# A change to a kernel

A Trainium2 kernel in Tile. Each change is traced through the code before it is run; then its result is given, and at the end why.

## The inputs

From the reference program:

~~~python
D_MODEL = 2048
BATCH = 1
SEQ = 256
DEPTH = 2
HEAD_DIM = 128
N_HEADS_BRANCH = 4
BRANCH_WIDTH = N_HEADS_BRANCH * HEAD_DIM
N_BRANCHES = 4
MIX_WIDTH = N_BRANCHES * BRANCH_WIDTH
MLA_Q_RANK = 384
MLA_KV_RANK = 256
MLA_NOPE = 128
MLA_ROPE = 64
MLA_V = 128
ROPE_THETA = 10000.0
DILATED_PATTERNS = ((128, 1), (512, 4), (2048, 16))
IDX_HEADS = 16
IDX_DIM = 64
TOPK_MAX = 256
DIFF_QK_DIM = HEAD_DIM // 2
REL_BUCKETS = 32
REL_MAX_DIST = 2048
N_BIAS_HEADS = 3 * N_HEADS_BRANCH
Q_BLOCK = 128
NORM_EPS = 1e-6
NEG_INF = -1e30
IN_SPLITS = (
    ("a_cq", MLA_Q_RANK), ("a_ckv", MLA_KV_RANK), ("a_krope", MLA_ROPE),
    ("b_q", BRANCH_WIDTH), ("b_k", BRANCH_WIDTH), ("b_v", BRANCH_WIDTH),
    ("c_q", BRANCH_WIDTH), ("c_k", BRANCH_WIDTH), ("c_v", BRANCH_WIDTH),
    ("c_qidx", IDX_HEADS * IDX_DIM), ("c_kidx", IDX_DIM), ("c_widx", IDX_HEADS),
    ("d_q", BRANCH_WIDTH), ("d_k", BRANCH_WIDTH), ("d_v", BRANCH_WIDTH),
    ("gate", MIX_WIDTH),
)
def setup_inputs(seed: int = 0) -> dict:
    key = jax.random.key(seed)
    ks = jax.random.split(key, 20)
    f32 = jnp.float32
    def nrm(k, shape, s):
        return jax.random.normal(k, shape, f32) * s
    def gain(k, shape):
        return 1.0 + 0.05 * jax.random.normal(k, shape, f32)
    return {
        "x": nrm(ks[0], (BATCH, SEQ, D_MODEL), 1.0),
        "c": nrm(ks[1], (BATCH, D_MODEL), 1.0),
        "w_ada": nrm(ks[2], (DEPTH, D_MODEL, 3 * D_MODEL), 0.5 * D_MODEL ** -0.5),
        "b_ada": nrm(ks[3], (DEPTH, 3 * D_MODEL), 0.02),
        "g_pre": gain(ks[4], (DEPTH, D_MODEL)),
        "g_post": gain(ks[5], (DEPTH, D_MODEL)),
        "w_in": nrm(ks[6], (DEPTH, D_MODEL, IN_WIDTH), D_MODEL ** -0.5),
        "g_q_a": gain(ks[7], (DEPTH, MLA_Q_RANK)),
        "w_uq_a": nrm(ks[8], (DEPTH, MLA_Q_RANK, N_HEADS_BRANCH * (MLA_NOPE + MLA_ROPE)), MLA_Q_RANK ** -0.5),
        "g_kv_a": gain(ks[9], (DEPTH, MLA_KV_RANK)),
        "w_ukv_a": nrm(ks[10], (DEPTH, MLA_KV_RANK, N_HEADS_BRANCH * (MLA_NOPE + MLA_V)), MLA_KV_RANK ** -0.5),
        "lam_q1": nrm(ks[11], (DEPTH, DIFF_QK_DIM), 0.1),
        "lam_k1": nrm(ks[12], (DEPTH, DIFF_QK_DIM), 0.1),
        "lam_q2": nrm(ks[13], (DEPTH, DIFF_QK_DIM), 0.1),
        "lam_k2": nrm(ks[14], (DEPTH, DIFF_QK_DIM), 0.1),
        "g_sub_d": gain(ks[15], (DEPTH, HEAD_DIM)),
        "w_out": nrm(ks[16], (DEPTH, MIX_WIDTH, D_MODEL), MIX_WIDTH ** -0.5),
        "rel_bias": nrm(ks[17], (REL_BUCKETS, N_BIAS_HEADS), 0.5),
    }
def setup_inputs(seed=0):
    import zlib
    import numpy as np
    out = dict(_drawn_inputs(seed))
    spreads = {}
    factors = {'g_q_a': 8.0,
     'g_kv_a': 6.258,
     'lam_q1': 3.455,
     'lam_k1': 3.439,
     'lam_q2': 4.1,
     'lam_k2': 4.663,
     'g_sub_d': 3.466}
    for name, (base, spread) in spreads.items():
        noise = np.random.default_rng([zlib.crc32(name.encode()), seed]).standard_normal(out[name].shape)
        drawn = base * np.exp(spread * noise) if base else spread * noise
        out[name] = __import__('jax').numpy.asarray(drawn.astype(out[name].dtype))
    for name, factor in factors.items():
        out[name] = (out[name] * factor).astype(out[name].dtype)
    return out
~~~

## The kernel

This version passes the check below. Parts that the changes do not touch are left out, as marked.

~~~python
import math
from contextlib import ExitStack, nullcontext
import concourse.bass as bass
import concourse.tile as tile
from concourse import mybir
from concourse._compat import with_exitstack
F32 = mybir.dt.float32
F32R = mybir.dt.float32r
AF = mybir.ActivationFunctionType
ALU = mybir.AluOpType
AX = mybir.AxisListType
P = 128
D = 2048
S = 256
T = S // P
KT = D // P
KQ = 4
NL = 2
NH = 4
EPS = 1e-6
NEG = -1e30
MARK = -3e38
QR = 384
GW0 = QR + 16
GW1 = 384
(IDX0, IDX1, B_Q, B_K, B_V, C_Q, C_K, C_V, D_Q, D_K, D_V, GATE) = range(12)
LAT_Q, LAT_KV = -2, -1
C_ID, C_COS, C_SIN, C_MASK, C_HOT, C_ADD, C_END = (0, 128, 384, 640, 896, 1280, 1664)
PACE = {"open": 0, "phase1": 1.75, "phase": 1.7, "last": 1.25, "gate0": 1.5, "gate1": 1.5, "gate2": 1.5, "gate3": 1.75, "d": 1, "out": 1.5, "next": 1}
PRIO = {"b": 0, "a": 50, "c": 50, "d": 0}
ORDER = ["X1ca2x03", "Xcax1203"]
LEAD = "bd"
EXTRA = 2
PACK = [0, 1]
PHASES = [[[0], [1], [2, 3], [4, 5], [6, 7]], [[0, 1, 2, 3], [4, 5, 6, 7]]]
UPTO = [[None, None, (0, 3), (0, 5), (0, 7)], [None, (1, 7)]]
HEAD = 4
K2 = KT // 2
NORM_ACT = 1
LATE = 10
OWN3 = 1
UNITS_OF = 12
SM_PAR, SM_LAM, SM_END = 16, 196, 708
N_PAR = 90
@with_exitstack
def trunk(ctx: ExitStack, tc: tile.TileContext, a):
    nc = tc.nc
    pool = lambda name, bufs=1, **kw: ctx.enter_context(tc.tile_pool(name=name, bufs=bufs, **kw))
# ... lines 49 to 51 left out
    lay = pool("lay")
    qkv = pool("qkv", 2)
    work = pool("work", 4)
    small = pool("small", 4)
# ... lines 56 to 59 left out
    psa = pool("psa", 3, space=bass.MemoryType.PSUM)
    psd = pool("psd", 1, space=bass.MemoryType.PSUM)
    cst = const.tile([P, C_HOT], F32, name="cst")
    sml = const.tile([P, SM_LAM], F32, name="sml")
    nc.sync.dma_start(sml, a["small"][:, 0:SM_LAM])
    c_sb = sml[:, 0:KT]
    xt = [big.tile([P, 4, S], F32, name=f"big{q}") for q in range(KQ)]
# ... lines 67 to 69 left out
    ident = cst[:, C_ID:C_ID + P]
    mhalf = const.tile([P, 8], F32, name="mhalf")
    nc.vector.memset(mhalf, -0.5)
    ones = const.tile([P, P], F32, name="ones")
    nc.vector.memset(ones, 1.0)
    def rsqrt_mean(out, ssq, n, w):
        ms = small.tile([P, 8], F32, name="ms")
        done = nc.vector.tensor_scalar(ms[:, :w], ssq, 1.0 / n, EPS, op0=ALU.mult, op1=ALU.add)
        nc.gpsimd.tensor_tensor(out, ms[:, :w], mhalf[:, :w], op=ALU.pow)
        return done.ins
    sc = const.tile([P, KT], F32, name="sc")
    crep = lay.tile([P, 12 * S], F32, name="strip")[:, 0:32 * KT].rearrange("p (k r) -> p k r", r=32)
    nc.scalar.activation(sc, c_sb, AF.Tanh, scale=0.5)
# ... lines 83 to 85 left out
    scb = const.tile([P, D], F32, name="scb")
    def make_row():
        row = a["c_row"]
        nc.gpsimd.dma_start(scb, bass.AP(tensor=row.tensor, offset=row.offset, ap=[[0, P], [1, D]]))
        for q in range(4):
            v = scb[:, 512 * q:512 * (q + 1)]
            th = work.tile([P, 512], F32, name="wk")
            nc.scalar.activation(th, v, AF.Tanh, scale=0.5)
            nc.vector.scalar_tensor_tensor(v, th, 1.0, v, op0=ALU.add, op1=ALU.mult)
    class Ada:
        def __init__(self):
            self.todo, self.loaded = [], []
            self.ps = self.part = None
            self.due = 0.0
            self.pace = 0
            self.behind = None
        def load(self):
            li, u, n = self.todo.pop(0)
            w = rawp.tile([P, 1024], F32, name="raw")
            nc.sync.dma_start(w, a["w_ada"][UNITS_OF * li + u - 2, n])
            self.loaded.append((li, u, n, w))
        def sum(self):
            while self.loaded:
                li, u, n, w = self.loaded.pop(0)
                if n == 0:
                    self.part = small.tile([P, 8], F32, name="part")
                with tc.issue_after(self.behind):
                    nc.vector.scalar_tensor_tensor(w, w, 0.5, scb[:, 1024 * (n % 2):1024 * (n % 2 + 1)],
                                                   op0=ALU.mult, op1=ALU.mult, accum_out=self.part[:, n:n + 1])
                if n == 7:
                    self.finish(layers[li], li, u)
        def columns(self, lhs, w, last, n):
            for q in range(4):
                nc.tensor.matmul(self.ps[32 * q:32 * q + 32, 0:n], lhs, w[:, n * q:n * (q + 1)],
                                 start=not self.started, stop=last, tile_position=(0, 32 * q))
            self.started = True
        def opening(self, L, k2):
            for c in range(K2):
                yield
                if c == 0:
                    self.ps, self.started = psd.tile([P, 512], F32, name="ada_ps"), False
                w = rawp.tile([P, 1024], F32, name="raw")
# ... lines 128 to 130 left out
            sb = work.tile([P, 512], F32, name="wk")
# ... lines 132 to 135 left out
        def modulation(self, L, k2, shift, scale):
            if k2 == 0:
                L.shift = lay.tile([P, KT], F32, name="shift", bufs=2)
                L.gain = lay.tile([P, KT], F32, name="gain", bufs=2)
            ks = slice(2 * k2, 2 * k2 + 2)
            nc.vector.tensor_add(L.shift[:, ks], shift, L.par[:, 2 * k2:2 * k2 + 2])
            g = L.gain[:, ks]
            nc.vector.scalar_tensor_tensor(g, scale, 1.0, L.par[:, 16 + 2 * k2:18 + 2 * k2],
                                           op0=ALU.add, op1=ALU.add)
            nc.vector.tensor_mul(g, g, L.par[:, 32 + 2 * k2:34 + 2 * k2])
        def finish(self, L, li, u):
            v = small.tile([P, 4], F32, name="parts")
# ... lines 148 to 150 left out
            else:
                h, j = (u - K2) // 2, (u - K2) % 2
                if j == 0:
                    self.gate = small.tile([P, 32], F32, name="gcol", bufs=1)
# ... lines 155 to 159 left out
                if j == 1:
                    turn = small.tile([P, 32], F32, name="grow", bufs=1)
                    nc.vector.transpose(turn, self.gate)
                    L.row[h] = row = dram.tile([8, 4, 32], F32, name=f"row{li}{h}")
                    for q in range(4):
                        nc.gpsimd.dma_start(row[:, q, :], turn[32 * q:32 * q + 8, :])
        def stage(self, name):
            self.pace = PACE[name]
        def add(self, li, u):
            self.todo += [(li, u, n) for n in range(8)]
        def run(self, pace):
            self.sum()
            self.due += pace
            while self.due >= 1 and self.todo and self.todo[0][:2] <= self.limit:
                self.due -= 1
                self.load()
        def until(self, li, u):
            self.sum()
            while self.todo and self.todo[0][:2] <= (li, u):
                self.load()
                if len(self.loaded) == 2:
                    self.sum()
            self.sum()
            self.due = 0.0
    ada = Ada()
    class Layer:
        def __init__(self):
            self.row = [None, None]
            self.xt = None
            self.mix = [None] * 4
        def mixed(self, g):
            if self.mix[g] is None:
                lead = "abcd".index(self.lead)
                self.mix[g] = big.tile([P, 4, S], F32, name=f"big{3 if g == lead else lead if g == 3 else g}")
            return self.mix[g]
        def cols(self, t, c, w):
            return self.x[t][c // 1024][:, c % 1024:c % 1024 + w]
    layers = [Layer() for _ in range(NL)]
    def load_small(li):
        L = layers[li]
        lam = work.tile([P, 4, 64], F32, name="wk")
# ... lines 201 to 203 left out
        sm = small.tile([P, 2], F32, name="lamsm")
        nc.vector.tensor_reduce(sm, pr, axis=AX.X, op=ALU.add)
        nc.scalar.activation(sm, sm, AF.Exp)
        L.lam = lay.tile([P, 1], F32, name="lamv", bufs=2)
# ... lines 208 to 210 left out
        L.gsub = lay.tile([P, 2], F32, name="gsub", bufs=2)
# ... lines 212 to 214 left out
    def make_strip():
        nonlocal strip
        strip = lay.tile([P, 12, S], F32, name="strip")
        hot = work.tile([P, 512], F32, name="wk")[0:32, 0:384]
        nc.gpsimd.dma_start(hot, a["cst"][0:32, C_HOT:C_ADD])
        addm = work.tile([P, 512], F32, name="wk")[0:12, 0:384]
        nc.gpsimd.dma_start(addm, a["cst"][0:12, C_ADD:C_END])
        rb = small.tile([32, 12], F32, name="rb", bufs=1)
        nc.gpsimd.dma_start(rb, a["rel_bias"])
        lp = psa.tile([P, 512], F32, name="att")[0:12, 0:384]
        nc.tensor.matmul(lp, rb, hot, start=True, stop=True)
        line = work.tile([P, 512], F32, name="wk")[0:12, 0:384]
        nc.vector.tensor_add(line, lp, addm)
        ld = dram.tile([12, 384], F32, name="line")
        nc.gpsimd.dma_start(ld, line)
        nc.gpsimd.dma_start(strip, bass.AP(tensor=ld.tensor, offset=ld.offset + 1, ap=[[1, P], [384, 12], [1, S]]))
    def strip_of(h0, nh, t):
        return strip[:, h0:h0 + nh, 0:P * (t + 1)][:, :, ::-1]
    def bank():
        return psm.tile([P, 512], F32, name="main")
    def split(src, w, to=None):
        hi, lo = to or (splp.tile([P, 1024], F32R, name=n)[:, :w] for n in ("whi", "wlo"))
        nc.scalar.copy(hi, src)
        ada.behind = nc.vector.tensor_sub(lo, src, hi).ins
        return hi, lo
    def weights(src, w, k2s, own=()):
        left = len(k2s)
        for k2 in k2s:
            raw = rawp.tile([P, 1024], F32, name="raw")[:, :2 * w]
            nc.sync.dma_start(raw, src[k2 // 2][:, 2 * w * (k2 % 2):2 * w * (k2 % 2 + 1)])
            hi, lo = (v.rearrange("p (a b) -> p a b", a=2) for v in split(raw, 2 * w, own[-left] if left <= len(own) else None))
            left -= 1
            for i in range(2):
                yield 2 * k2 + i, hi, lo, i
            if k2 % 2 or len(k2s) == 1:
                ada.run(ada.pace)
    def mm3(out, sh, sl, mh, ml, first, last):
        kw = dict(skip_group_check=True)
        nc.tensor.matmul(out, sh, mh, start=first, stop=False, **kw)
        nc.tensor.matmul(out, sh, ml, start=False, stop=False, **kw)
        nc.tensor.matmul(out, sl, mh, start=False, stop=last, **kw)
    class Act:
        def __init__(self):
            self.h = [hp.tile([P, 4, S], F32R, name=f"act_hi{q}") for q in range(KQ)]
            self.l = [hp.tile([P, 4, S], F32R, name=f"act_lo{q}") for q in range(KQ)]
        def at(self, kt, ts=slice(0, S)):
            return self.h[kt // 4][:, kt % 4, ts], self.l[kt // 4][:, kt % 4, ts]
    def tok_major(act, src, w, k2s, extra=0, ps=None, span=None, late=0, own=()):
        if ps is None:
            ps = [bank(), bank()]
        k0, k1 = span or (2 * k2s[0], 2 * k2s[-1] + 1)
        def tokens(t, kt, wh, wl, i):
            ah, al = act.at(kt, slice(t * P, (t + 1) * P))
            mm3(ps[t][:, 0:w], ah, al, wh[:, i, 0:w], wl[:, i, 0:w], kt == k0, kt == k1)
        held = []
        for n, (kt, wh, wl, i) in enumerate(weights(src, w + extra, k2s, own)):
            if n >= KT - late:
                held.append((kt, wh, wl, i))
                tokens(0, *held[-1])
                continue
            for t in range(T):
                tokens(t, kt, wh, wl, i)
            if extra:
                mm3(ps[0][0:extra, 256:512], wh[:, i, w:w + extra], wl[:, i, w:w + extra],
                    *act.at(kt), False, kt == k1)
        for x in held:
            tokens(1, *x)
        return ps
    def feat_major(act, src, k2s):
        ps = [bank(), bank()]
        k0, k1 = 2 * k2s[0], 2 * k2s[-1] + 1
        for kt, wh, wl, i in weights(src, 512, k2s):
            for m in range(4):
                ms = slice(m * P, (m + 1) * P)
                mm3(ps[m // 2][:, m % 2 * S:(m % 2 + 1) * S], wh[:, i, ms], wl[:, i, ms], *act.at(kt), kt == k0 and m % 2 == 0, kt == k1)
        return ps
    def latent(L, g, k2s, **kw):
        if g == LAT_Q:
            return tok_major(L.act, a["w_g0"][L.li], GW0, k2s, **kw)
        return tok_major(L.act, a["w_g1"][L.li], 256, k2s, GW1 - 256, **kw)
    def project(L, g, k2s, old=None):
        if g in (LAT_Q, LAT_KV):
            ps = latent(L, g, k2s)
        elif g in (B_V, C_V, D_V):
            ps = tok_major(L.act, a["w_g"][L.li, g], 512, k2s)
        else:
            ps = feat_major(L.act, a["w_g"][L.li, g], k2s)
        put(L, g, ps, k2s[0] > 0, old)
    def put(L, g, ps, add, old=None):
        dst = L.dest[g]
        for t, w in enumerate({LAT_Q: (GW0, GW0), LAT_KV: (512, 256)}.get(g, (512, 512))):
            d = dst[t] if g == LAT_KV else dst[:, t, :]
            if add:
                nc.vector.tensor_add(d, d if old is None else old[:, t, :], ps[t][:, :w])
            else:
                nc.scalar.copy(d, ps[t][:, :w])
    def norm_rows_of_turned(L):
        acc = work.tile([P, 2, S], F32, name="on", bufs=1)
        for k2 in range(K2):
            sq = work.tile([P, 2, S], F32, name="wk") if k2 else acc
# ... lines 315 to 326 left out
    def rms_row(L, t, ss):
        rstd = small.tile([P, 1], F32, name="rstd")
        rsqrt_mean(rstd, ss, D, 1)
        row_of(L, t, rstd)
    def row_of(L, t, rstd):
        if t == 0:
            L.rrow = lay.tile([P, S], F32, name="rrow")
        dg = work.tile([P, 512], F32, name="wk")[:, 0:P]
        done = nc.vector.tensor_scalar(dg, ident, rstd, None, op0=ALU.mult)
        rp = bank()[:, 0:P]
        nc.tensor.matmul(rp, ones, dg, start=True, stop=True)
        nc.scalar.copy(L.rrow[:, t * P:(t + 1) * P], rp)
        return done.ins
    def turned(L, k2):
        tp = psa.tile([P, 2, S], F32, name="att")
        for t in range(T):
            for j in range(2):
                kt = 2 * k2 + j
                nc.tensor.transpose(tp[:, j, t * P:(t + 1) * P], L.cols(t, kt * P, P), ident)
        return tp
    def modulated(L, k2):
        if L.xt is not None:
            tp = L.xt[k2 // 2][:, 2 * (k2 % 2):2 * (k2 % 2) + 2, :]
        else:
            tp = L.tp.pop(0) if L.tp else turned(L, k2)
        full = work.tile([P, 2, S], F32, name="wk")
        for j in range(2):
            kt = 2 * k2 + j
            f, shift = full[:, j, :], L.shift[:, kt:kt + 1]
            hi, lo = L.act.at(kt)
            nc.vector.scalar_tensor_tensor(f, tp[:, j, :], L.gain[:, kt:kt + 1], L.rrow,
                                           op0=ALU.mult, op1=ALU.mult)
            nc.scalar.activation(hi, f, AF.Identity, bias=shift)
            done = nc.vector.scalar_tensor_tensor(lo, f, shift, hi, op0=ALU.add, op1=ALU.subtract)
        ada.behind = done.ins
    UNITS = ((0, (0, 1, 2, 3)), (1, (0, 1)), (1, (2, 3)))
    def scaled(out, src, by):
        if NORM_ACT:
            nc.scalar.activation(out, src, AF.Copy, scale=by)
        else:
            nc.vector.tensor_scalar(out, src, by, None, op0=ALU.mult)
    def exps(lg, nh, sw):
        mx = small.tile([P, 4], F32, name="mx", bufs=8)
        sm = small.tile([P, 4], F32, name="sm", bufs=8)
        nc.vector.tensor_reduce(mx[:, :nh], lg, axis=AX.X, op=ALU.max)
        nc.vector.tensor_scalar(mx[:, :nh], mx[:, :nh], -1.0, None, op0=ALU.mult)
        for i in range(nh):
            nc.scalar.activation(lg[:, i, :], lg[:, i, :], AF.Exp, bias=mx[:, i:i + 1],
                                 accum_out=sm[:, i:i + 1])
        return sm
    def transposed(pr):
        tp = psa.tile([P, 512], F32, name="att")
        for b in range(4):
            nc.tensor.transpose(tp[:, b * P:(b + 1) * P], pr[:, b * P:(b + 1) * P], ident)
        pt = work.tile([P, 512], F32, name="pt", bufs=2)
        nc.scalar.copy(pt, tp)
        return pt
    def attention(L, qk, v, scale, bias, base, gated=False):
        units = []
        for (t, heads), lgt in zip(UNITS, L.spare):
            nh, sw = len(heads), P * (t + 1)
            ps = psa.tile([P, 512], F32, name="att")
# ... lines 389 to 393 left out
        for t, heads, nh, sw, lgt, lg in units:
            sm = exps(lg, nh, sw)
            rc = small.tile([P, 4], F32, name="rc")
# ... lines 397 to 400 left out
            po = psa.tile([P, 512], F32, name="att")
# ... lines 402 to 412 left out
    def strip_bias(h0):
        def bias(t, heads):
            return strip_of(h0 + heads[0], len(heads), t)
        return bias
    def plain_qk(q, k):
        def qk(lv, t, heads, sw):
            for i, h in enumerate(heads):
                nc.tensor.matmul(lv[:, i, :], q[:, h, t * P:(t + 1) * P], k[:, h, 0:sw], start=True, stop=True)
        return qk
    def swapped(dst, src, n):
        for b in range(0, n, 32):
            nc.scalar.copy(dst[b:b + 32], src[b ^ 32:(b ^ 32) + 32])
    def rope(dsts, plain, swap, n):
        tmp = work.tile([P, 512], F32, name="wk")
        nc.vector.tensor_mul(tmp[:n, 0:256], swap, cst[:n, C_SIN:C_SIN + S])
        nc.vector.tensor_mul(tmp[:n, 256:512], plain, cst[:n, C_COS:C_COS + S])
        for dst in dsts:
            nc.vector.tensor_add(dst, tmp[:n, 0:256], tmp[:n, 256:512])
    def latents(L):
        L.lat = (qkv.tile([P, 5, S], F32R, name="lat_hi", bufs=1), qkv.tile([P, 5, S], F32R, name="lat_lo", bufs=1))
        L.kidx = qkv.tile([P, S], F32, name="kidx", bufs=1)
        L.wid = qkv.tile([P, T, 16], F32, name="wid", bufs=1)
        L.kr = qkv.tile([P, 2, S], F32, name="kr", bufs=1)
# ... lines 436 to 438 left out
        for src, w, k0, g0 in (((lq[:, 0, :], lq[:, 1, :]), QR, 0, 48), (lkv, 256, 3, 51)):
            n = w // P
            ss = small.tile([P, 2], F32, name="ss")
            rstd = small.tile([P, 2], F32, name="rstd")
            for t in range(T):
                jk = work.tile([P, 512], F32, name="wk")
                nc.scalar.activation(jk[:, :w], src[t][:, 0:w], AF.Square, accum_out=ss[:, t:t + 1])
            rsqrt_mean(rstd, ss, w, 2)
            for t in range(T):
                xt = work.tile([P, 512], F32, name="wk")
                nc.vector.tensor_scalar(xt[:, :w], src[t][:, 0:w], rstd[:, t:t + 1], None, op0=ALU.mult)
                tp = psa.tile([P, 512], F32, name="att")
# ... lines 451 to 460 left out
        if PACK[L.li]:
            kk = big.tile([P, 2, 512], F32R, name="big2")
# ... lines 463 to 465 left out
        sw = work.tile([P, 512], F32, name="wk")[0:64, 0:256]
        swapped(sw, e0, 64)
        rope((L.kr[0:64, 0, :], L.kr[64:P, 1, :]), e0[0:64, :], sw, 64)
    def branch_a(L, gated):
        (lh, ll), kr = L.lat, L.kr
        qn = qkv.tile([P, 4, S], F32, name="q")
        kn = qkv.tile([P, 4, S], F32, name="k")
        va = qkv.tile([P, T, 512], F32, name="v")
        qr = qkv.tile([P, 2, S], F32, name="qr", bufs=1)
        def up(src, w, n):
            raw = rawp.tile([P, 1024], F32, name="raw")[:, :w]
            nc.sync.dma_start(raw, src)
            return [v.rearrange("p (k c) -> p k c", k=n) for v in split(raw, w)]
        def feat(out, wh, wl, c, k0, n, first):
            for kt in range(n):
                mm3(out, wh[:, kt, c:c + P], wl[:, kt, c:c + P], lh[:, k0 + kt, :], ll[:, k0 + kt, :],
                    first and kt == 0, kt == n - 1)
        wh, wl = up(a["w_uq"][L.li, 0], 768, 3)
# ... lines 484 to 486 left out
        sw = work.tile([P, 2, S], F32, name="wk")
# ... lines 488 to 496 left out
        wh, wl = up(a["w_ukv"][L.li, 0], 1024, 2)
# ... lines 498 to 502 left out
        wh, wl = up(a["w_ukv"][L.li, 1], 1024, 2)
# ... lines 504 to 509 left out
        def qk(lv, t, heads, sw):
            for i, h in enumerate(heads):
                nc.tensor.matmul(lv[:, i, :], qn[:, h, t * P:(t + 1) * P], kn[:, h, 0:sw], start=True, stop=False)
                nc.tensor.matmul(lv[:, i, :], qr[:, h // 2, t * P:(t + 1) * P], kr[:, h % 2, 0:sw],
                                 start=False, stop=True)
        def bias(t, heads):
            return cst[:, C_MASK + P * (1 - t):C_MASK + S].unsqueeze(1).to_broadcast(
                [P, len(heads), P * (t + 1)])
        attention(L, qk, va, 192.0 ** -0.5, bias, 0, gated)
    def index_scores(L, g):
# ... lines 520 to 524 left out
        if PACK[L.li]:
            qp = big.tile([P, 2, 4, P], F32R, name="big3")
# ... lines 527 to 530 left out
        for t in range(T):
            sw = P * (t + 1)
            for jp in range(2):
                for r in range(2):
                    rs = slice(64 * r, 64 * r + 64)
                    dp = psa.tile([P, 512], F32, name="att")
# ... lines 537 to 543 left out
                    rl = work.tile([P, 512], F32, name="wk")
# ... lines 545 to 550 left out
    def index_select(L):
        for t in range(T):
            s = L.sc[t]
            for _ in range(S // 4 // 8):
                m8 = small.tile([P, 8], F32, name="m8")
                nc.vector.max(m8, s)
                nc.vector.match_replace(s, m8, s, MARK)
            nc.vector.tensor_scalar(s, s, -2e38, NEG, op0=ALU.is_gt, op1=ALU.mult)
            for h in range(NH):
                nc.gpsimd.tensor_add(L.cb[t][:, h, :], strip_of(4 + h, 1, t)[:, 0, :], s)
    def branch_d(L, gated):
        q, k, v = heads_of(L, (D_Q, D_K, D_V))
        units = []
        for n, (t, heads) in enumerate(UNITS):
            nh, sw = len(heads), P * (t + 1)
            lps = [psa.tile([P, 512], F32, name="att").rearrange("p (h s) -> p h s", h=nh) for _ in range(2)]
# ... lines 567 to 577 left out
        for t in range(T):
            on = work.tile([P, 512], F32, name="on", bufs=1)
            ssq = small.tile([P, 4], F32, name="dss")
            rst = small.tile([P, 4], F32, name="drs")
            r1s = small.tile([P, 4], F32, name="dr1")
            for tt, heads, nh, sw, e, lgs in units:
# ... lines 584 to 588 left out
                r2 = small.tile([P, 4], F32, name="rc")
                nc.vector.reciprocal(r2[:, :nh], sms[1][:, :nh])
                cf = small.tile([P, 4], F32, name="cf")
# ... lines 592 to 597 left out
                po = psa.tile([P, 512], F32, name="att")
# ... lines 599 to 606 left out
            jk = work.tile([P, 512], F32, name="wk")
# ... lines 608 to 614 left out
            tp = psa.tile([P, 512], F32, name="att")
# ... lines 616 to 623 left out
    QKV = {"b": (B_Q, B_K, B_V), "c": (C_Q, C_K, C_V), "d": (D_Q, D_K, D_V)}
    def buffers(L):
        acc = lay.tile([P, 2 * GW0 + 768], F32, name="lat_acc")
        idx = lay.tile([P, D], F32, name="idx")
        L.spare = [acc[:, 512 * j:512 * (j + 1)] for j in range(3)]
        L.spare4 = [idx[:, 512 * j:512 * (j + 1)] for j in range(4)] + L.spare[:2]
        idx = idx.rearrange("p (g t c) -> p g t c", g=2, t=2)
        L.dest = {LAT_Q: acc[:, 0:2 * GW0].rearrange("p (t c) -> p t c", t=2),
                  LAT_KV: (acc[:, 2 * GW0:2 * GW0 + 512], acc[:, 2 * GW0 + 512:]),
                  IDX0: idx[:, 0], IDX1: idx[:, 1]}
        cbuf = lay.tile([P, 1920], F32, name="cbuf")
        L.sc = [cbuf[:, 1536:1664], cbuf[:, 1664:1920]]
        L.cb = [cbuf[:, 0:512].rearrange("p (h s) -> p h s", h=NH),
                cbuf[:, 512:1536].rearrange("p (h s) -> p h s", h=NH)]
    def qkv_buffers(L, gs):
        for g, n in zip(gs, "qkv"):
            L.dest[g] = qkv.tile([P, 2, 512], F32, name=n)
    def heads_of(L, gs):
        q, k = (L.dest[g].rearrange("p t (a s) -> p (t a) s", a=2) for g in gs[:2])
        return q, k, L.dest[gs[2]]
    def after(L, g):
        if g == LAT_KV:
            latents(L)
        elif g == IDX0:
            index_scores(L, 0)
        elif g == IDX1:
            index_scores(L, 1)
            index_select(L)
        elif g == (B_V if L.lead == "b" else D_V):
            (branch_b if L.lead == "b" else branch_d)(L, False)
    def branch_b(L, gated):
        q, k, v = heads_of(L, (B_Q, B_K, B_V))
        attention(L, plain_qk(q, k), v, P ** -0.5, strip_bias(0), 1, gated)
    def branch_c(L, gated):
        q, k, v = heads_of(L, (C_Q, C_K, C_V))
        attention(L, plain_qk(q, k), v, P ** -0.5,
                  lambda t, heads: L.cb[t][:, heads[0]:heads[0] + len(heads), :], 2, gated)
    def gate(L, g, first=False):
        gp = feat_major(L.act, a["w_g"][L.li, GATE + g], range(K2))
        for b in range(2):
            th = work.tile([P, 2, S], F32, name="wk")
            gv = gp[b].rearrange("p (j s) -> p j s", j=2)
            m = L.mixed(g)[:, 2 * b:2 * b + 2, :]
            nc.scalar.activation(th, gv, AF.Tanh, scale=0.5)
            if first:
                nc.vector.scalar_tensor_tensor(m, th, 1.0, gv, op0=ALU.add, op1=ALU.mult)
            else:
                nc.vector.scalar_tensor_tensor(th, th, 1.0, gv, op0=ALU.add, op1=ALU.mult)
                nc.vector.scalar_tensor_tensor(m, th, 0.5, m, op0=ALU.mult, op1=ALU.mult)
    def layer(li):
        L = layers[li]
        L.li = li
# ... lines 676 to 685 left out
        L.act = Act()
        buffers(L)
        L.lead, other = LEAD[li], "bd".replace(LEAD[li], "")
        first = (LAT_Q, LAT_KV, IDX0, IDX1) + QKV[L.lead] + QKV["c"]
# ... lines 690 to 692 left out
        for n, k2s in enumerate(PHASES[li]):
# ... lines 694 to 700 left out
            if li == 1 and n == 0:
                lat = [[bank(), bank()] for _ in range(2)]
                for kq in range(2):
                    half = [2 * kq, 2 * kq + 1]
                    for k2 in half:
                        modulated(L, k2)
                    for ps, g in zip(lat, first):
                        latent(L, g, half, ps=ps, span=(0, 7))
            else:
                lat = []
# ... lines 711 to 732 left out
            if not end:
                for g in begun:
                    project(L, g, k2s)
                if li == 0 and n - 1 < EXTRA:
                    g = QKV[other][3 - n]
                    begun[g] = L.dest[g] = big.tile([P, 2, 512], F32, name=f"big{n - 1}")
# ... lines 739 to 765 left out
        for kt in range(0, KT, 2):
# ... lines 767 to 771 left out
        gg = []
        for h in range(2):
            gg.append(qkv.tile([P, 1024], F32, name="qk"[h]))
# ... lines 775 to 778 left out
        x = [[big.tile([P, 1024], F32, name=f"big{2 * t + h}") for h in range(2)] for t in range(T)]
# ... lines 780 to 782 left out
        last = li == NL - 1
        if not last:
            layers[li + 1].x = x
        sums = small.tile([P, T, 4, 4], F32, name="sums", bufs=1)
        if not last:
            for t in range(T):
                for n in range(4):
                    jk = work.tile([P, 512], F32, name="wk")
                    nc.scalar.activation(jk, x[t][n // 2][:, 512 * (n % 2):512 * (n % 2) + 512], AF.Square,
                                         accum_out=sums[:, t, 1, n:n + 1])
        ygs = []
        for n in range(4):
            late, own = 0, ()
            if n == 3:
                late = LATE
                own = [[qkv.tile([P, 5, S], F32R, name=f"lat_{v}", bufs=1).rearrange("p k s -> p (k s)")[:, 0:1024]
                        for v in ("hi", "lo")]]
                sp = lay.tile([P, D], F32R, name="idx")
                own.append([sp[:, 0:1024], sp[:, 1024:2048]])
                if OWN3:
                    own.insert(0, [lay.tile([P, 2 * GW0 + 768], F32R, name="lat_acc")[:, 0:1024],
                                   lay.tile([P, 1920], F32R, name="cbuf")[:, 0:1024]])
# ... lines 805 to 807 left out
            with tc.manual_schedule(engines={mybir.EngineType.PE}) if n == 3 else nullcontext():
                ps = tok_major(act, a["w_out"][li, n], 512, range(K2), late=late, own=own)
            yg = qkv.tile([P, T, 512], F32, name="vqkv"[n])
            ygs.append(yg)
            def part(t, m):
                return x[t][m // 2][:, 512 * (m % 2):512 * (m % 2) + 512]
            def evict(t, behind):
                jk = work.tile([P, 512], F32, name="wk")
                nc.scalar.activation(jk, ps[t], AF.Square, accum_out=sums[:, t, 0, n:n + 1])
                with tc.issue_after(behind):
                    nc.vector.tensor_mul(yg[:, t, :], ps[t], gg[n // 2][:, 512 * (n % 2):512 * (n % 2) + 512])
                if not last:
                    jk = work.tile([P, 512], F32, name="wk")
                    nc.scalar.activation(jk, yg[:, t, :], AF.Square, accum_out=sums[:, t, 2, n:n + 1])
                    jk = work.tile([P, 512], F32, name="wk")
                    nc.vector.scalar_tensor_tensor(jk, yg[:, t, :], 2.0, part(t, n), op0=ALU.mult, op1=ALU.mult,
                                                   accum_out=sums[:, t, 3, n:n + 1])
            def output_norm(t, behind):
                ss = small.tile([P, 4], F32, name="ss")
                rstd = small.tile([P, 1], F32, name="rstd")
                with tc.issue_after(behind):
                    nc.vector.tensor_reduce(ss[:, 0:1], sums[:, t, 0, :], axis=AX.X, op=ALU.add)
                return ss, rstd, rsqrt_mean(rstd, ss[:, 0:1], D, 1)
            def input_norm(t, ss, rstd):
                nc.vector.tensor_reduce(ss[:, 1:4], sums[:, t, 1:4, :], axis=AX.X, op=ALU.add)
                sn = small.tile([P, 1], F32, name="sn", bufs=2)
                nc.vector.scalar_tensor_tensor(sn, ss[:, 2:3], rstd, ss[:, 3:4], op0=ALU.mult, op1=ALU.add)
                nc.vector.scalar_tensor_tensor(sn, sn, rstd, ss[:, 1:2], op0=ALU.mult, op1=ALU.add)
                nc.vector.tensor_scalar(sn, sn, 0.0, None, op0=ALU.max)
                rstd2 = small.tile([P, 1], F32, name="rstd2", bufs=2)
                return rstd2, rsqrt_mean(rstd2, sn, D, 1)
            def updated(t, ms, rstd, behind):
                for m in ms:
                    with tc.issue_after(behind):
                        behind = nc.vector.scalar_tensor_tensor(part(t, m), ygs[m][:, t, :], rstd, part(t, m),
                                                                op0=ALU.mult, op1=ALU.add).ins
                return behind
# ... lines 845 to 847 left out
            elif last:
                for t in range(T):
                    evict(t, ada.behind)
                    ss, rstd, done = output_norm(t, ada.behind)
# ... lines 852 to 854 left out
            else:
                N = layers[li + 1]
                evict(0, ada.behind)
                ss0, r0, done = output_norm(0, ada.behind)
                row0, done = input_norm(0, ss0, r0)
                done = updated(0, range(4), r0, done)
                with tc.issue_after(done):
                    done = row_of(N, 0, row0)
                evict(1, done)
                ss1, r1, done = output_norm(1, done)
                row1, done = input_norm(1, ss1, r1)
                done = updated(1, (0, 1), r1, done)
                with tc.issue_after(done):
                    done = row_of(N, 1, row1)
                updated(1, (2, 3), r1, done)
                N.tp = [turned(N, k2) for k2 in range(3)]
                for t in range(T):
                    for h in range(2):
                        nc.sync.dma_start(x_dram[t * P:(t + 1) * P, 1024 * h:1024 * (h + 1)], x[t][h])
    x_dram = dram.tile([S, D], F32, name="x_mid")
    for li in range(NL):
# ... lines 876 to 878 left out
    ada.pace = 0
    for u in range(2, K2):
        ada.add(0, u)
    for li in range(NL):
# ... lines 883 to 886 left out
def _constants():
# ... lines 888 to 891 left out
    half = 32
    inv = (f(10000.0) ** (-np.arange(half, dtype=f) / f(half))).astype(f)
    ang = np.arange(S, dtype=f)[None, :] * inv[:, None]
    c[:, C_COS:C_COS + S] = np.tile(np.cos(ang), (4, 1))
    c[:, C_SIN:C_SIN + S] = np.tile(np.concatenate([-np.sin(ang), np.sin(ang)]), (2, 1))
# ... lines 897 to 904 left out
    mult = (off <= 128).astype(int) + (off % 4 == 0) + (off % 16 == 0)
# ... lines 906 to 927 left out
    ss = wa[:, :, :, 0:2].reshape(NL, 2, 1024, 2, K2, 2, P).transpose(0, 4, 3, 5, 1, 6, 2).reshape(NL, K2, 8, P, 1024)
    gt = wa[:, :, :, 2].reshape(NL, 2, 1024, 4, 4, P).transpose(0, 3, 4, 1, 5, 2).reshape(NL, 4, 8, P, 1024)
    r["w_ada"] = np.ascontiguousarray(np.concatenate([ss, gt], axis=1).reshape(NL * UNITS_OF, 8, P, 1024)[2:])
    ss = i["w_ada"][0].reshape(D, 3, D)[:, 0:2, 0:512].reshape(K2, 2, P, 2, 2, 2, 4, 32)
    r["w_ada0"] = np.ascontiguousarray(ss.transpose(4, 0, 2, 1, 6, 3, 5, 7)).reshape(2, K2, P, 1024)
    cols = lambda v: v.reshape(NL, -1, P).transpose(0, 2, 1)
# ... lines 934 to 953 left out
def kernel(**inputs):
# ... lines 955 to 961 left out
    for name, arr in _layout(inputs).items():
        arrays[f"in_{name}_dram"] = arr
        aps[name] = nc.dram_tensor(f"in_{name}_dram", arr.shape, _mybir.dt.from_np(arr.dtype),
                                   kind="ExternalInput").ap()
    aps["out"] = nc.dram_tensor("out_0_dram", (S, D), _mybir.dt.float32, kind="ExternalOutput").ap()
# ... lines 967 to 971 left out
~~~

## The check

Each version is built for the chip and then run in the instruction-level simulator with its race detector on. The run must end, and the outputs must be finite and agree with the reference within bounds. A version can fail by a data race, a semaphore race, a deadlock, NaN or inf, wrong values, a read of memory that it has not written, or a refusal by the build. The simulator fills memory that was never written with NaN and refuses most reads of bytes that still belong to an earlier tile. Tile gives a tile its slot at its first write; tiles of one tag take their slots in the order in which the code first writes them, while other ready work may be reordered; a deadlock over slots is found when the kernel is built.

## Change 1, to the kernel above

~~~diff
--- before.py
+++ after.py
@@ -26,7 +26,7 @@
 (IDX0, IDX1, B_Q, B_K, B_V, C_Q, C_K, C_V, D_Q, D_K, D_V, GATE) = range(12)
 LAT_Q, LAT_KV = -2, -1
 C_ID, C_COS, C_SIN, C_MASK, C_HOT, C_ADD, C_END = (0, 128, 384, 640, 896, 1280, 1664)
-PACE = {"open": 0, "phase1": 1.75, "phase": 1.7, "last": 1.25, "gate0": 1.5, "gate1": 1.5, "gate2": 1.5, "gate3": 1.75, "d": 1, "out": 1.5, "next": 1}
+PACE = {"open": 0, "phase1": 1.75, "phase": 1.7, "last": 1.25, "gate0": 1.5, "gate1": 1.5, "gate2": 1.5, "gate3": 1.75, "d": 1, "out": 1.5, "next": 1, "none": 0}
 PRIO = {"b": 0, "a": 50, "c": 50, "d": 0}
 ORDER = ["X1ca2x03", "Xcax1203"]
 LEAD = "bd"
@@ -74,9 +74,8 @@
     nc.vector.memset(ones, 1.0)
     def rsqrt_mean(out, ssq, n, w):
         ms = small.tile([P, 8], F32, name="ms")
-        done = nc.vector.tensor_scalar(ms[:, :w], ssq, 1.0 / n, EPS, op0=ALU.mult, op1=ALU.add)
+        nc.vector.tensor_scalar(ms[:, :w], ssq, 1.0 / n, EPS, op0=ALU.mult, op1=ALU.add)
         nc.gpsimd.tensor_tensor(out, ms[:, :w], mhalf[:, :w], op=ALU.pow)
-        return done.ins
     sc = const.tile([P, KT], F32, name="sc")
     crep = lay.tile([P, 12 * S], F32, name="strip")[:, 0:32 * KT].rearrange("p (k r) -> p k r", r=32)
     nc.scalar.activation(sc, c_sb, AF.Tanh, scale=0.5)
@@ -252,33 +251,38 @@
         kw = dict(skip_group_check=True)
         nc.tensor.matmul(out, sh, mh, start=first, stop=False, **kw)
         nc.tensor.matmul(out, sh, ml, start=False, stop=False, **kw)
-        nc.tensor.matmul(out, sl, mh, start=False, stop=last, **kw)
+        return nc.tensor.matmul(out, sl, mh, start=False, stop=last, **kw).ins
     class Act:
         def __init__(self):
             self.h = [hp.tile([P, 4, S], F32R, name=f"act_hi{q}") for q in range(KQ)]
             self.l = [hp.tile([P, 4, S], F32R, name=f"act_lo{q}") for q in range(KQ)]
         def at(self, kt, ts=slice(0, S)):
             return self.h[kt // 4][:, kt % 4, ts], self.l[kt // 4][:, kt % 4, ts]
-    def tok_major(act, src, w, k2s, extra=0, ps=None, span=None, late=0, own=()):
+    def tok_major(act, src, w, k2s, extra=0, ps=None, span=None, late=0, own=(), between=None, marks=None):
         if ps is None:
             ps = [bank(), bank()]
         k0, k1 = span or (2 * k2s[0], 2 * k2s[-1] + 1)
         def tokens(t, kt, wh, wl, i):
             ah, al = act.at(kt, slice(t * P, (t + 1) * P))
-            mm3(ps[t][:, 0:w], ah, al, wh[:, i, 0:w], wl[:, i, 0:w], kt == k0, kt == k1)
+            return mm3(ps[t][:, 0:w], ah, al, wh[:, i, 0:w], wl[:, i, 0:w], kt == k0, kt == k1)
         held = []
         for n, (kt, wh, wl, i) in enumerate(weights(src, w + extra, k2s, own)):
-            if n >= KT - late:
+            if n >= 2 * len(k2s) - late:
                 held.append((kt, wh, wl, i))
-                tokens(0, *held[-1])
+                end = tokens(0, *held[-1])
                 continue
             for t in range(T):
                 tokens(t, kt, wh, wl, i)
             if extra:
                 mm3(ps[0][0:extra, 256:512], wh[:, i, w:w + extra], wl[:, i, w:w + extra],
                     *act.at(kt), False, kt == k1)
+        if between:
+            between(end)
         for x in held:
-            tokens(1, *x)
+            with tc.issue_after(end):
+                end = tokens(1, *x)
+            if marks is not None:
+                marks.append(end)
         return ps
     def feat_major(act, src, k2s):
         ps = [bank(), bank()]
@@ -332,23 +336,25 @@
         if t == 0:
             L.rrow = lay.tile([P, S], F32, name="rrow")
         dg = work.tile([P, 512], F32, name="wk")[:, 0:P]
-        done = nc.vector.tensor_scalar(dg, ident, rstd, None, op0=ALU.mult)
+        nc.vector.tensor_scalar(dg, ident, rstd, None, op0=ALU.mult)
         rp = bank()[:, 0:P]
         nc.tensor.matmul(rp, ones, dg, start=True, stop=True)
         nc.scalar.copy(L.rrow[:, t * P:(t + 1) * P], rp)
-        return done.ins
-    def turned(L, k2):
-        tp = psa.tile([P, 2, S], F32, name="att")
-        for t in range(T):
-            for j in range(2):
-                kt = 2 * k2 + j
-                nc.tensor.transpose(tp[:, j, t * P:(t + 1) * P], L.cols(t, kt * P, P), ident)
-        return tp
+    def turned(L, t, kq, behind=None):
+        tp = psa.tile([P, 4, P], F32, name="att")
+        for j in range(4):
+            with tc.issue_after(behind) if behind is not None else nullcontext():
+                nc.tensor.matmul(tp[:, j, :], L.cols(t, (4 * kq + j) * P, P), L.dg[:, t, :], start=True, stop=True)
+        full = work.tile([P, 4, P], F32, name="wk")
+        hi, lo = (v[kq][:, :, t * P:(t + 1) * P] for v in (L.act.h, L.act.l))
+        for j in range(4):
+            kt = 4 * kq + j
+            nc.scalar.activation(full[:, j, :], tp[:, j, :], AF.Identity, bias=L.shift[:, kt:kt + 1],
+                                 scale=L.gain[:, kt:kt + 1])
+        nc.scalar.copy(hi, full)
+        ada.behind = nc.vector.tensor_sub(lo, full, hi).ins
     def modulated(L, k2):
-        if L.xt is not None:
-            tp = L.xt[k2 // 2][:, 2 * (k2 % 2):2 * (k2 % 2) + 2, :]
-        else:
-            tp = L.tp.pop(0) if L.tp else turned(L, k2)
+        tp = L.xt[k2 // 2][:, 2 * (k2 % 2):2 * (k2 % 2) + 2, :]
         full = work.tile([P, 2, S], F32, name="wk")
         for j in range(2):
             kt = 2 * k2 + j
@@ -698,16 +704,24 @@
             else:
                 ada.stage(("last", "next")[li] if end else ("phase", "phase1")[li])
             ada.limit = upto or (1, UNITS_OF)
+            lat = []
             if li == 1 and n == 0:
-                lat = [[bank(), bank()] for _ in range(2)]
-                for kq in range(2):
-                    half = [2 * kq, 2 * kq + 1]
-                    for k2 in half:
-                        modulated(L, k2)
-                    for ps, g in zip(lat, first):
-                        latent(L, g, half, ps=ps, span=(0, 7))
+                for kq, mark in zip(range(2), L.marks):
+                    turned(L, 0, kq, mark)
+                def others(end):
+                    for kq in range(2):
+                        turned(L, 1, kq, end)
+                    L.rest()
+                ada.pace = 0
+                lat.append(latent(L, LAT_Q, k2s, late=8, between=others, own=[
+                    [qkv.tile([P, 5, S], F32R, name=f"lat_{v}", bufs=1).rearrange("p k s -> p (k s)")[:, 0:2 * GW0]
+                     for v in ("hi", "lo")]]))
+                ada.stage("phase1")
+            elif li == 1:
+                for kq in range(2, KQ):
+                    for t in range(T):
+                        turned(L, t, kq)
             else:
-                lat = []
                 for k2 in k2s:
                     modulated(L, k2)
             if li == 0 and n == 0:
@@ -789,7 +803,7 @@
                 for n in range(4):
                     jk = work.tile([P, 512], F32, name="wk")
                     nc.scalar.activation(jk, x[t][n // 2][:, 512 * (n % 2):512 * (n % 2) + 512], AF.Square,
-                                         accum_out=sums[:, t, 1, n:n + 1])
+                                         scale=D ** -0.5, accum_out=sums[:, t, 1, n:n + 1])
         ygs = []
         for n in range(4):
             late, own = 0, ()
@@ -805,37 +819,48 @@
                 if li == 0:
                     ada.until(1, 3)
                     ada.pace = 0
-            with tc.manual_schedule(engines={mybir.EngineType.PE}) if n == 3 else nullcontext():
-                ps = tok_major(act, a["w_out"][li, n], 512, range(K2), late=late, own=own)
+            marks = []
+            ps = tok_major(act, a["w_out"][li, n], 512, range(K2), late=late, own=own, marks=marks)
             yg = qkv.tile([P, T, 512], F32, name="vqkv"[n])
             ygs.append(yg)
             def part(t, m):
                 return x[t][m // 2][:, 512 * (m % 2):512 * (m % 2) + 512]
             def evict(t, behind):
                 jk = work.tile([P, 512], F32, name="wk")
-                nc.scalar.activation(jk, ps[t], AF.Square, accum_out=sums[:, t, 0, n:n + 1])
+                nc.scalar.activation(jk, ps[t], AF.Square, scale=D ** -0.5, accum_out=sums[:, t, 0, n:n + 1])
                 with tc.issue_after(behind):
-                    nc.vector.tensor_mul(yg[:, t, :], ps[t], gg[n // 2][:, 512 * (n % 2):512 * (n % 2) + 512])
+                    done = nc.vector.tensor_mul(yg[:, t, :], ps[t], gg[n // 2][:, 512 * (n % 2):512 * (n % 2) + 512]).ins
                 if not last:
                     jk = work.tile([P, 512], F32, name="wk")
-                    nc.scalar.activation(jk, yg[:, t, :], AF.Square, accum_out=sums[:, t, 2, n:n + 1])
+                    nc.scalar.activation(jk, yg[:, t, :], AF.Square, scale=D ** -0.5, accum_out=sums[:, t, 2, n:n + 1])
                     jk = work.tile([P, 512], F32, name="wk")
-                    nc.vector.scalar_tensor_tensor(jk, yg[:, t, :], 2.0, part(t, n), op0=ALU.mult, op1=ALU.mult,
-                                                   accum_out=sums[:, t, 3, n:n + 1])
-            def output_norm(t, behind):
-                ss = small.tile([P, 4], F32, name="ss")
+                    done = nc.vector.scalar_tensor_tensor(jk, yg[:, t, :], 2.0 / D, part(t, n), op0=ALU.mult,
+                                                          op1=ALU.mult, accum_out=sums[:, t, 3, n:n + 1]).ins
+                return done
+            def early(t):
+                base = small.tile([P, 4], F32, name=f"base{t}", bufs=1)
+                nc.vector.tensor_reduce(base, sums[:, t, :, 0:3], axis=AX.X, op=ALU.add)
+                if not last:
+                    nc.vector.tensor_add(base[:, 1:2], base[:, 1:2], sums[:, t, 1, 3:4])
+                nc.vector.tensor_scalar(base[:, 0:2], base[:, 0:2], EPS, None, op0=ALU.add)
+                return base
+            def output_norm(t, base, behind):
+                ms = small.tile([P, 8], F32, name="ms")
                 rstd = small.tile([P, 1], F32, name="rstd")
                 with tc.issue_after(behind):
-                    nc.vector.tensor_reduce(ss[:, 0:1], sums[:, t, 0, :], axis=AX.X, op=ALU.add)
-                return ss, rstd, rsqrt_mean(rstd, ss[:, 0:1], D, 1)
-            def input_norm(t, ss, rstd):
-                nc.vector.tensor_reduce(ss[:, 1:4], sums[:, t, 1:4, :], axis=AX.X, op=ALU.add)
-                sn = small.tile([P, 1], F32, name="sn", bufs=2)
-                nc.vector.scalar_tensor_tensor(sn, ss[:, 2:3], rstd, ss[:, 3:4], op0=ALU.mult, op1=ALU.add)
-                nc.vector.scalar_tensor_tensor(sn, sn, rstd, ss[:, 1:2], op0=ALU.mult, op1=ALU.add)
-                nc.vector.tensor_scalar(sn, sn, 0.0, None, op0=ALU.max)
+                    done = nc.vector.tensor_add(ms[:, 0:1], base[:, 0:1], sums[:, t, 0, 3:4]).ins
+                nc.gpsimd.tensor_tensor(rstd, ms[:, 0:1], mhalf[:, 0:1], op=ALU.pow)
+                return rstd, done
+            def input_norm(t, base, rstd, behind):
+                sn = small.tile([P, 4], F32, name="sn", bufs=2)
+                with tc.issue_after(behind):
+                    nc.vector.tensor_add(sn[:, 2:4], base[:, 2:4], sums[:, t, 2:4, 3])
+                nc.vector.scalar_tensor_tensor(sn[:, 0:1], sn[:, 2:3], rstd, sn[:, 3:4], op0=ALU.mult, op1=ALU.add)
+                nc.vector.scalar_tensor_tensor(sn[:, 0:1], sn[:, 0:1], rstd, base[:, 1:2], op0=ALU.mult, op1=ALU.add)
+                done = nc.vector.tensor_scalar(sn[:, 0:1], sn[:, 0:1], EPS, None, op0=ALU.max).ins
                 rstd2 = small.tile([P, 1], F32, name="rstd2", bufs=2)
-                return rstd2, rsqrt_mean(rstd2, sn, D, 1)
+                nc.gpsimd.tensor_tensor(rstd2, sn[:, 0:1], mhalf[:, 0:1], op=ALU.pow)
+                return rstd2, done
             def updated(t, ms, rstd, behind):
                 for m in ms:
                     with tc.issue_after(behind):
@@ -845,32 +870,34 @@
             if n < 3:
                 for t in range(T):
                     evict(t, ada.behind)
+                if n == 2:
+                    bases = [early(t) for t in range(T)]
             elif last:
                 for t in range(T):
-                    evict(t, ada.behind)
-                    ss, rstd, done = output_norm(t, ada.behind)
+                    done = evict(t, ada.behind)
+                    rstd, done = output_norm(t, bases[t], done)
                     for m in range(4):
                         done = updated(t, [m], rstd, done)
                         nc.sync.dma_start(a["out"][t * P:(t + 1) * P, 512 * m:512 * (m + 1)], part(t, m))
             else:
                 N = layers[li + 1]
-                evict(0, ada.behind)
-                ss0, r0, done = output_norm(0, ada.behind)
-                row0, done = input_norm(0, ss0, r0)
-                done = updated(0, range(4), r0, done)
-                with tc.issue_after(done):
-                    done = row_of(N, 0, row0)
-                evict(1, done)
-                ss1, r1, done = output_norm(1, done)
-                row1, done = input_norm(1, ss1, r1)
-                done = updated(1, (0, 1), r1, done)
-                with tc.issue_after(done):
-                    done = row_of(N, 1, row1)
-                updated(1, (2, 3), r1, done)
-                N.tp = [turned(N, k2) for k2 in range(3)]
+                N.dg = lay.tile([P, T, P], F32, name="rrow")
+                r1 = [None] * T
+                done = ada.behind
                 for t in range(T):
-                    for h in range(2):
-                        nc.sync.dma_start(x_dram[t * P:(t + 1) * P, 1024 * h:1024 * (h + 1)], x[t][h])
+                    done = evict(t, done)
+                    r1[t], done = output_norm(t, bases[t], done)
+                    r2, done = input_norm(t, bases[t], r1[t], done)
+                    done = updated(t, (0, 1), r1[t], done)
+                    with tc.issue_after(done):
+                        done = nc.vector.tensor_scalar(N.dg[:, t, :], ident, r2, None, op0=ALU.mult).ins
+                N.marks = marks[6], marks[8]
+                def rest(x=x, r1=r1, updated=updated):
+                    for t in range(T):
+                        updated(t, (2, 3), r1[t], ada.behind)
+                        for h in range(2):
+                            nc.gpsimd.dma_start(x_dram[t * P:(t + 1) * P, 1024 * h:1024 * (h + 1)], x[t][h])
+                N.rest = rest
     x_dram = dram.tile([S, D], F32, name="x_mid")
     for li in range(NL):
         layers[li].par = sml[:, SM_PAR + N_PAR * li:SM_PAR + N_PAR * (li + 1)]
~~~

### Trace

1. Hunks in order.
- `PACE` gains "none".
- `rsqrt_mean` returns nothing.
- `mm3` returns its last matmul; `tok_major` gains `between`, `marks`, a new `late` test and `issue_after(end)` around held tokens.
- `row_of` returns nothing; `turned` becomes a matmul against `L.dg` into psa "att" [P,4,P], then writes `act_hi`/`act_lo` through "wk"; `modulated` reads only `L.xt`.
- Layer 1 phase 0: `turned`, `others`, one LAT_Q `latent` with `late=8` and own tiles "lat_hi"/"lat_lo"; phase 1 turns kq 2, 3.
- The Square of x gets `scale=D ** -0.5`.
- Output stage: manual schedule removed; `evict` scaled; new `early` (tags "base0", "base1"); new `output_norm`, `input_norm`.
- `bases` formed at n == 2; `N.dg` on tag "rrow"; `N.marks`; `rest` defers half of `updated` and the `x_dram` stores, now on gpsimd.

2. Who writes `sums`? It is `small.tile([P, T, 4, 4], F32, name="sums", bufs=1)`, allocated anew in each layer. Index order is [t, row, n].
- Row 0: `accum_out=sums[:, t, 0, n:n + 1]` in `evict`, in both layers.
- Row 1: the Square loop under `if not last:`.
- Rows 2 and 3: inside `evict`, under `if not last:`.
With `last = li == NL - 1`, layer 1 writes row 0 only: 2 × 4 = 8 of the 32 words per partition.

3. Who reads it in `early`? `nc.vector.tensor_reduce(base, sums[:, t, :, 0:3], ...)` reads shape [P,4,3], all four rows, columns 0 to 2, into `base` [P,4]. The call `if n == 2: bases = [early(t) for t in range(T)]` sits under `if n < 3:` with no test on `last`. Only the following `tensor_add` is guarded by `if not last:`.
- Layer 0, n = 2: evict for n = 0, 1, 2 has written columns 0 to 2 of rows 0, 2, 3, and the loop wrote row 1, columns 0 to 3. Every word read has a writer.
- Layer 1, n = 2, t = 0: row 0 is words 0 to 2, written. Rows 1 to 3 are words 4–6, 8–10, 12–14, with no writer in this tile. For t = 1 the same holds for words 20–22, 24–26, 28–30.

4. What do those bytes hold? The tag has one slot, so layer 1's tile takes the slot of layer 0's `sums`, and those words were last written under layer 0's tile. The old code in the last layer read only `sums[:, t, 0, :]`; `input_norm`, the reader of rows 1 to 3, ran only in the `else` branch. Does an unseen line fill the rows? The allocation, the Square loop and `ygs = []` are printed in a row, and the diff shows the lines between `own` and `tok_major` as `ada` calls only. No memset of `sums` exists. The results `base[:, 1:4]` go unused in layer 1, since `output_norm` takes `base[:, 0:1]`, so the output values would be untouched; the read itself covers bytes of an earlier tile, which the simulator refuses. This occurs on every schedule.

5. `end` and `marks` in `tok_major`. For w_out, `k2s = range(8)`, so `2 * len(k2s)` = 16 = KT, as before. With late = 0 nothing is held and `between` is None, so the unbound `end` is never touched. With `LATE = 10`, n = 6..15 are held, `marks` gets 10 entries, and indices 6 and 8 exist. For the LAT_Q call, `k2s` = [0,1,2,3], threshold 8 − 8 = 0, all eight kt are held and `end` is bound before `between(end)`.

6. Slots for held weights. LAT_Q holds 4 splits at once. `left` runs 4, 3, 2, 1 and `len(own)` = 1, so k2 = 0, 1, 2 come from `splp` and k2 = 3 from `own[-1]`. The own view is 0:800 of 5 × 256 = 1280 columns, matching `2 * w` = 2 × 400. Three `splp` slots per tag are live together. The w_out case holds 5 splits with 3 own, needing two. The `bufs` of `splp` is in lines left out, so this stays open as a possible build deadlock.

7. PE order with `marks`. `turned(L, 0, kq, mark)` matmuls follow held token-1 matmuls 6 and 8 of layer 0. They need `x[0][0]` updated and `N.dg[:, 0, :]`, which depend on `ps[0]`, complete before any held token-1 matmul, and on a DVE chain starting at `ada.behind`. Their writes to `act_hi{kq}` belong to the new `Act()`, whose slot frees after layer 0's readers; those are w_out matmuls that wait on nothing from `turned`. The chain of edges points forward; no cycle appears in printed lines.

8. PSUM in `turned`. `tp` [P,4,128] fp32 is 2048 bytes, one bank. Four matmuls each use `start=True, stop=True` on disjoint columns. The Trainium skill, "PSUM — Partial Sum Buffer", states that a first matmul clears the written-bits of the bank and not the data; nothing accumulates, so blocks 0 to 2 survive. The result is out[f, tok] = x[tok, f] · r2[tok], the transposed normalised x; Identity with `scale=gain`, `bias=shift` gives the old modulation. ScalarE reading PSUM with [P,1] SBUF pointers is legal. kq = 1 reads `L.shift[:, 4:8]`; the `until` call that provides them is left out.

9. Columns read against updates. kq 0, 1 read columns 0..1023 = `x[t][0]`, updated by `updated(t, (0, 1), ...)`. kq 2, 3 read `x[t][1]`, updated in `rest`, which is traced in phase 0, before phase 1. `r1` uses "rstd" with 4 slots, 2 live. `rest` keeps `ygs[2]` (tag "k") and `ygs[3]` (tag "v") live into layer 1, traced before the projections; the position of `qkv_buffers` is left out but slots come at first write. `N.dg` [P,2,128] equals the 1 KiB of "rrow", and both halves are written before `turned` reads them.

10. Arithmetic. Square with scale D^-0.5 yields v²/D; `2.0 / D` scales the cross term. `ms` = columns 0–2 + EPS + column 3. `sn` = (Σyg²/D · r + 2Σyg·x/D) · r + Σx²/D + EPS, the mean square of x + r·yg plus EPS. `sums[:, t, 2:4, 3]` is [P,2], written by evict at n = 3 in layer 0. The formulas agree.

11. `lat` now has one entry instead of two; its consumer, lines 711 to 732, is left out, as is the reader of `x_dram`.

12. Weighing. Step 6 and step 11 are open only on unseen lines. Steps 3 and 4 give a fault certain on every schedule: in layer 1, at n == 2, `tensor_reduce(base, sums[:, t, :, 0:3])` reads rows 1 to 3 that this tile never wrote and that hold layer 0's data. The forecast is a refused read of another tile's bytes.

Verdict before the run: it reads memory that it has not written, or goes out of bounds (chance of passing: 7 in 100).

### Result

The version read memory that it had not written, or went out of bounds.

~~~text
RuntimeError: Attempt to read data for sbuf tensor sums_11463 (id: 1659) accessed memory that's potentially conflicting with
  - sums_5612 (line 800, id: 797)
~~~

## Trying a fix

Steps 3 and 4 found it: `sums_11463` (id 1659) is layer 1's tile, read by `early`, and `sums_5612` (line 800, id 797) is layer 0's. The repair is to keep the last layer to row 0, in `base` too.

~~~diff
--- before.py
+++ after.py
@@ -840,8 +840,9 @@
             def early(t):
                 base = small.tile([P, 4], F32, name=f"base{t}", bufs=1)
-                nc.vector.tensor_reduce(base, sums[:, t, :, 0:3], axis=AX.X, op=ALU.add)
+                rows, w = (1, 1) if last else (4, 2)
+                nc.vector.tensor_reduce(base[:, 0:rows], sums[:, t, 0:rows, 0:3], axis=AX.X, op=ALU.add)
                 if not last:
                     nc.vector.tensor_add(base[:, 1:2], base[:, 1:2], sums[:, t, 1, 3:4])
-                nc.vector.tensor_scalar(base[:, 0:2], base[:, 0:2], EPS, None, op0=ALU.add)
+                nc.vector.tensor_scalar(base[:, 0:w], base[:, 0:w], EPS, None, op0=ALU.add)
                 return base
             def output_norm(t, base, behind):
~~~

Layer 1 now reduces three written words of row 0 per `t` and adds `EPS` only to `base[:, 0:1]`, the one column `output_norm` reads there. Layer 0 keeps four rows and two columns. No tile or byte is added. The remaining risk is a value error or race that the refused read hid, in layer 1's final output or on a left-out line; the printed arithmetic agrees, so a pass is likely. Chance of passing: 88 in 100.

The patched version passed the check.

The run confirms that the refused read is gone and that the check names no second fault; the patched version was not run on a chip. Limiting the reduce to row 0 in the last layer removes the read, and `w` keeps the `EPS` add off the column now left unwritten: a cure. It adds no order and gives up no part of the change. The two edits inside `early` were not tested apart.

## Why change 1 failed

The deciding rule is the simulator's refusal to read bytes that still belong to an earlier tile, which the check states and the message reports; that the results go unused does not excuse the read. Before the change the last layer was protected because it never calls `input_norm`. By the code only the checker objects: each row reduces into its own column, and the last layer uses `base[:, 0:1]` alone.

The trace in hindsight. The forecast was right, and steps 3 and 4 decided it. Step 8 is false on one point: it calls the `until` call left out, but the diff's context prints `ada.until(1, 3)` under `if li == 0:`, before the `tok_major` call. By the slices in `modulation`, units up to 3 likely fill `L.shift` through column 7. Steps 6, 9 and 11 rested on left-out lines: the `bufs` of `splp`, the position of `qkv_buffers`, the consumer of `lat`. The failing version built and ran into layer 1's output stage, which settles the slot deadlock doubt of step 6. The patched version differs from it in `early` alone, so the doubts of steps 7, 8, 9 and 11 close for the simulator. No second fault was named.

To carry over. When a change merges guarded reads into one wider reduce over a per-layer tile such as `sums`, list for each layer which rows and columns are written before the reduce, leaving out the writes under `if not last:` in the last layer, and check that the new slice covers only those, even where the extra results go unused.
